# A change to a kernel

A Trainium2 kernel in Tile for eight cores. Each change is traced through the code before it is run; then its result is given, and at the end why.

## The inputs

From the reference program:

~~~python
D_MODEL = 1024
BATCH = 1
SEQ = 512
DEPTH = 2
HEAD_DIM = 64
GRID_W = 64
NEG_INF = -1e30
MLA_HEADS = 4
MLA_NOPE = 64
MLA_ROPE = 32
MLA_V = 64
Q_LORA = 256
KV_LORA = 128
ROPE_THETA = 10000.0
Q_BLOCK = 128
SWA_HEADS = 4
SWA_KV_HEADS = 2
SWA_HALF = 128
NA_HEADS = 4
NA_KH_MAX = 8
NA_KW = 16
DIL_CONFIGS = ((128, 1), (512, 4), (2048, 16))
DIL_GROUPS = 3
DIL_HEADS = 4
T5_BUCKETS = 32
T5_MAX_DIST = 1024
T5_HEADS = SWA_HEADS + DIL_GROUPS * DIL_HEADS
N_BRANCH = 4
BRANCH_W = 256
D_FF = 4 * D_MODEL
PLE_DIM = 256
SPLIT_WIDTHS = (Q_LORA, KV_LORA, MLA_ROPE,
                SWA_HEADS * HEAD_DIM, SWA_KV_HEADS * HEAD_DIM, SWA_KV_HEADS * HEAD_DIM,
                3 * NA_HEADS * HEAD_DIM, 3 * DIL_GROUPS * DIL_HEADS * HEAD_DIM,
                N_BRANCH * D_MODEL)
IN_COLS = sum(SPLIT_WIDTHS)
kernel_name = 'hybrid_gated_parallel_encoder'
_drawn_inputs = setup_float32
def setup_float32(seed: int = 0) -> dict:
    key = jax.random.key(0)
    ks = jax.random.split(key, 22)
    beta = (8 * DEPTH) ** -0.25
    def nrm(k, shape, scale):
        return jax.random.normal(k, shape, jnp.float32) * scale
    L = DEPTH
    return {
        'x': nrm(ks[0], (BATCH, SEQ, D_MODEL), 1.0),
        'p': nrm(ks[1], (DEPTH, BATCH, SEQ, PLE_DIM), 1.0),
        'ln_emb_g': 1.0 + nrm(ks[2], (D_MODEL,), 0.02),
        'ln_emb_b': nrm(ks[3], (D_MODEL,), 0.02),
        'rel_bias': nrm(ks[4], (T5_BUCKETS, T5_HEADS), 0.2),
        'w_in': nrm(ks[5], (L, D_MODEL, IN_COLS), D_MODEL ** -0.5),
        'mla_q_norm': 1.0 + nrm(ks[6], (L, Q_LORA), 0.02),
        'mla_w_uq': nrm(ks[7], (L, Q_LORA, MLA_HEADS * (MLA_NOPE + MLA_ROPE)), Q_LORA ** -0.5),
        'mla_kv_norm': 1.0 + nrm(ks[8], (L, KV_LORA), 0.02),
        'mla_w_ukv': nrm(ks[9], (L, KV_LORA, MLA_HEADS * (MLA_NOPE + MLA_V)), KV_LORA ** -0.5),
        'swa_sink': nrm(ks[10], (L, SWA_HEADS), 1.0),
        'na_rpb': nrm(ks[11], (L, NA_HEADS, 2 * NA_KH_MAX - 1, 2 * NA_KW - 1), 0.2),
        'w_branch': nrm(ks[12], (L, N_BRANCH, BRANCH_W, D_MODEL), BRANCH_W ** -0.5),
        'w_out': nrm(ks[13], (L, D_MODEL, D_MODEL), beta * D_MODEL ** -0.5),
        'ln1_g': 1.0 + nrm(ks[14], (L, D_MODEL), 0.02),
        'ln1_b': nrm(ks[15], (L, D_MODEL), 0.02),
        'w_ff1': nrm(ks[16], (L, D_MODEL, D_FF), beta * D_MODEL ** -0.5),
        'w_ff2': nrm(ks[17], (L, D_FF, D_MODEL), beta * D_FF ** -0.5),
        'w_ple': nrm(ks[18], (L, PLE_DIM, D_MODEL), beta * PLE_DIM ** -0.5),
        'w_ple_gate': nrm(ks[19], (L, D_MODEL, D_MODEL), D_MODEL ** -0.5),
        'ln2_g': 1.0 + nrm(ks[20], (L, D_MODEL), 0.02),
        'ln2_b': nrm(ks[21], (L, D_MODEL), 0.02),
    }
def setup_float32(seed=0):
    import zlib
    import numpy as np
    out = dict(_drawn_inputs(seed))
    spreads = {}
    factors = {'ln_emb_g': 2.865,
     'ln_emb_b': 2.749,
     'rel_bias': 8.0,
     'mla_q_norm': 8.0,
     'mla_kv_norm': 8.0,
     'swa_sink': 64.0,
     'na_rpb': 7.831}
    for name, (base, spread) in spreads.items():
        noise = np.random.default_rng([zlib.crc32(name.encode()), seed]).standard_normal(out[name].shape)
        drawn = base * np.exp(spread * noise) if base else spread * noise
        out[name] = jnp.asarray(drawn.astype(out[name].dtype))
    for name, factor in factors.items():
        out[name] = (out[name] * factor).astype(out[name].dtype)
    return out
def setup_inputs():
    return {k: jnp.asarray(v).astype(jnp.bfloat16) for k, v in setup_float32(0).items()}
~~~

## The kernel

This version passes the check below. Parts that the changes do not touch are left out, as marked.

~~~python
import numpy as np
from concourse import bass, mybir
BF = mybir.dt.bfloat16
F32 = mybir.dt.float32
F16 = mybir.dt.float16
ALU = mybir.AluOpType
ACT = mybir.ActivationFunctionType
AX = mybir.AxisListType
G8 = [list(range(8))]
C8 = ("core_a", "core_b", "hbm")
ALPHA = 4.0 ** 0.25
NEG = -1e30
def input_shard_spec():
    return {
        "x": (None, C8, None),
        "w_branch": (None, None, None, C8),
        "w_ff1": (None, None, C8),
        "w_ff2": (None, C8, None),
        "w_ple": (None, None, C8),
        "w_ple_gate": (None, None, C8),
    }
def _bf16(a):
    import ml_dtypes
    return np.ascontiguousarray(a).astype(ml_dtypes.bfloat16)
def _bucket(rel):
    n = np.abs(rel)
    big = 8 + (np.log(np.maximum(n, 1).astype(np.float32) / np.float32(8)) / np.float32(np.log(128.0)) * np.float32(8)).astype(np.int32)
    big = np.minimum(big, 15)
    return np.where(rel > 0, 16, 0) + np.where(n < 8, n, big)
def _tables():
# ... lines 31 to 50 left out
    st = np.clip(c - 8, 0, 48)
    okc = (c[None, :] >= st[:, None]) & (c[None, :] < st[:, None] + 16)
    nm = np.where(okc, 0.0, NEG)
    na = np.zeros((2, 128, 512), np.float32)
    na[0] = np.tile(nm, (2, 8))
# ... lines 56 to 71 left out
    rt = np.zeros((2, 128, 512), np.float32)
# ... lines 73 to 80 left out
def kernel(tc, ins, outs):
# ... lines 82 to 85 left out
    na_d = nc.inline_tensor(_bf16(na_np), name="tbl_na")
    fl_d = nc.inline_tensor(fl_np, name="tbl_fl")
    cs_d = nc.inline_tensor(np.ascontiguousarray(cs_np.astype(np.float32)), name="tbl_cs")
    rt_d = nc.inline_tensor(rt_np, name="tbl_rt")
# ... lines 90 to 95 left out
    eye_d = nc.inline_tensor(_bf16(eye_np), name="tbl_eye")
    tq_d = nc.dram_tensor("toep", [8, 1024], BF)
    pid = nc.sync.partition_id()
    par = nc.sync.snap(pid % 2)
# ... lines 100 to 102 left out
    def B(v, lo, hi):
        return v.with_bounds(min_val=lo, max_val=hi)
    def sel(a, b):
        return nc.sync.snap(B(a + par * B(b - a, -8000, 8000), 0, 7900))
# ... lines 107 to 117 left out
    with contextlib.ExitStack() as es:
        cp = es.enter_context(tc.sbuf_pool(name="const", bufs=1))
        wp = es.enter_context(tc.sbuf_pool(name="wts", bufs=1))
        ap = es.enter_context(tc.sbuf_pool(name="acts", bufs=1))
        tp = es.enter_context(tc.sbuf_pool(name="tmp", bufs=2))
        pp = es.enter_context(tc.psum_pool(name="ps", bufs=1))
        def psum(tag, shape=(128, 512), dt=F32):
            return pp.tile(list(shape), dt, tag=tag, name=tag, bufs={"m": 2, "s": 3, "o": 2, "g": 1}[tag])
        dma = nc.sync.dma_start
        adma = nc.scalar.dma_start
        es.enter_context(tc.manual_schedule(engines={mybir.EngineType.PE}))
        V, S, T = nc.vector, nc.scalar, nc.tensor
        SYNC = mybir.DependencyInfo(mybir.DependencyClass.Sync, mybir.DependencyReason.DATA)
        def ldma(out, in_, after=None):
            d = nc.sync.dma_start(out=out, in_=in_)
            if after is not None:
                tc.add_manual_dep(d.ins, after.ins.name, SYNC, reason="hold the load back")
            return d
        def allgather(dst, src, pattern="R p f -> S p R f"):
            with tc.collective(replica_groups=G8, shared_outs=[dst], sems=1) as cc:
                (recv,) = cc.sems
                inc = cc.remote_dma_broadcast_einops(dst, src, remote_sem=recv, repeat=pattern)
                cc.wait_inc(recv, inc, acquire=[dst])
        def alltoall(dst, src, pattern="R p S f -> S p R f"):
            with tc.collective(replica_groups=G8, shared_outs=[dst], sems=1) as cc:
                (recv,) = cc.sems
                inc = cc.remote_dma_broadcast_einops(dst, src, remote_sem=recv, rearrange=pattern)
                cc.wait_inc(recv, inc, acquire=[dst])
        xt = ap.tile([64, 1024], BF, name="xt", tag="bigD")
        dma(xt[:], ins["x"][0, :, :])
        cst_b = cp.tile([128, 768], BF, name="cst_b")
        adma(cst_b[:, 0:256], eye_d[:, 0:256])
        I, J = cst_b[:, 0:128], cst_b[:, 128:256]
        mmask = cst_b[:, 256:768]
        lnrE = cp.tile([16, 128], BF, name="lnrE")
        for j, nm in enumerate(("ln_emb_g", "ln_emb_b")):
            adma(lnrE[8 * j : 8 * j + 8, :], ins[nm][:].rearrange("(a b) -> a b", b=128))
        lnr = cp.tile([64, 128], BF, name="lnr")
        for j, nm in enumerate(("ln1_g", "ln1_b", "ln2_g", "ln2_b")):
            adma(lnr[16 * j : 16 * j + 16, :], ins[nm][:, :].rearrange("l (a b) -> (l a) b", b=128))
        scr = cp.tile([128, 8], F32, name="scr")
        nc.gpsimd.memset(scr[:], 1.0)
        def warm(func, after=None):
            S.activation(scr[0:1, 0:1], scr[0:1, 1:2] if after is None else after, func, scale=0.0)
        warm(ACT.Sqrt)
        fl = cp.tile([128, 8], F32, name="fl")
        dma(fl[:], fl_d[bass.ds(pid, 1), :, :].rearrange("o p f -> (o p) f"))
        fA, fB, fB8, fS, penA, penB = (fl[:, i : i + 1] for i in range(6))
        mhalf = cp.tile([128, 1], F32, name="mhalf")
        nc.gpsimd.memset(mhalf[:], -0.5)
        ones = cp.tile([128, 128], BF, name="ones")
        nc.gpsimd.memset(ones[:], 1.0)
        onem = cp.tile([128, 128], BF, name="onem")
        nc.gpsimd.memset(onem[:], 1.0 / 1024)
        W = []
        for l in range(2):
# ... lines 174 to 177 left out
            ):
                w[nm] = wp.tile(shp, BF, name=f"w{nm}{l}")
            W.append(w)
        def wcols(l, off, n):
            return ins["w_in"][l, :, bass.ds(off, n)].rearrange("(k p) c -> p k c", p=128)
        def load_x(l, after=None):
            w = W[l]
            w["x"] = wp.tile([128, 8, 448], BF, name=f"wx{l}", tag="wx")
            ldma(w["x"][:, :, 0:416], ins["w_in"][l, :, 0:416].rearrange("(k p) c -> p k c", p=128), after)
            nc.gpsimd.tensor_copy(w["x"][:, :, 416:432], w["x"][:, :, 400:416])
            nc.gpsimd.tensor_copy(w["x"][:, :, 432:448], w["x"][:, :, 384:400])
        def load_proj(l, after=None, names=("q", "k", "qk0", "v")):
            w = W[l]
            for nm, n in (("qk0", 128), ("q", 128), ("k", 128), ("v", 192)):
                if nm not in names:
                    continue
                w[nm] = wp.tile([128, 8, n], BF, name=f"w{nm}{l}", tag=f"w{nm}")
            for nm, parts in (("q", ("q1", "q2")), ("k", ("k1", "k2")), ("qk0", ("q0", "k0")), ("v", ("v0", "v1", "v2"))):
                if nm not in names:
                    continue
                for j, o in enumerate(parts):
                    ldma(w[nm][:, :, j * 64 : j * 64 + 64], wcols(l, offs[o], 64), after)
        def load_mla(l, after=None):
            w = W[l]
            ldma(w["gq"][:], ins["mla_q_norm"][l, :].rearrange("(k p) -> p k", p=128), after)
            ldma(w["gkv"][:], ins["mla_kv_norm"][l, :].rearrange("(k p) -> p k", p=128), after)
            ldma(w["uq"][:, :, 0:96], ins["mla_w_uq"][l, :, bass.ds(hh * 96, 96)].rearrange("(k p) c -> p k c", p=128), after)
            nc.gpsimd.tensor_copy(w["uq"][:, :, 96:112], w["uq"][:, :, 80:96])
            nc.gpsimd.tensor_copy(w["uq"][:, :, 112:128], w["uq"][:, :, 64:80])
            ldma(w["ukv"][:], ins["mla_w_ukv"][l, :, bass.ds(hh * 128, 128)], after)
            nc.gpsimd.tensor_scalar(w["uq"][:], w["uq"][:], fA, None, op0=ALU.mult)
            nc.gpsimd.tensor_scalar(w["ukv"][:, 0:64], w["ukv"][:, 0:64], fA, None, op0=ALU.mult)
        def load_gates(l, after=None):
            W[l]["g"] = wp.tile([128, 8, 4, 128], BF, name=f"wg{l}", tag="wg")
            for n in range(4):
                ldma(W[l]["g"][:, :, n, :], wcols(l, pid * 128 + (4000 + 1024 * n), 128), after)
        def load_br(l, after=None):
            wb = ins["w_branch"]
            for n, (half, slot) in enumerate(((0, 0), (1, 0), (1, 1), (0, 2))):
                ldma(W[l]["br"][half * 64 : half * 64 + 64, slot, :, :], wb[l, n, :, :].rearrange("(h p) c -> p h c", p=64), after)
        def load_o(l, after=None):
            W[l]["o"] = wp.tile([128, 8, 1024], BF, name=f"wo{l}", tag="wo")
            for j in range(2):
                ldma(W[l]["o"][:, 4 * j : 4 * j + 4, :], ins["w_out"][l, 512 * j : 512 * j + 512, :].rearrange("(k p) c -> p k c", p=128), after)
        def load_ff(l, after1=None, after2=None):
            w = W[l]
            for nm, shp in (("f1", [128, 8, 512]), ("f2", [128, 4, 1024]), ("pg", [128, 8, 128])):
                w[nm] = wp.tile(shp, BF, name=f"w{nm}{l}", tag=f"w{nm}")
            ldma(w["f1"][:], ins["w_ff1"][l, :, :].rearrange("(k p) c -> p k c", p=128), after1)
            ldma(w["pg"][:], ins["w_ple_gate"][l, :, :].rearrange("(k p) c -> p k c", p=128), after1)
            ldma(w["f2"][:], ins["w_ff2"][l, :, :].rearrange("(k p) c -> p k c", p=128), after2 or after1)
        rb = cp.tile([99, 4], BF, name="rb")
        nc.gpsimd.memset(rb[0:96, :], 0.0)
        dma(rb[96:99, :], rb_d[96:99, :])
        oht = ap.tile([99, 1024], BF, name="oht", tag="bigB")
# ... lines 233 to 239 left out
        nr = ap.tile([2, 1024], BF, name="nr", tag="res")
        nc.gpsimd.memset(nr[:], NEG)
        with nc.allow_non_contiguous_dma(reason="small relative bias table"):
# ... lines 243 to 247 left out
        csown = cp.tile([128, 64], F32, name="csown")
        dma(csown[64:128, :], cs_d[:, bass.ds(pid * 64, 64)])
        load_mla(0)
        sk = cp.tile([128, 2], BF, name="sk")
# ... lines 252 to 254 left out
        sink = cp.tile([128, 2, 3], F32, name="sink")
        nc.gpsimd.memset(sink[:], NEG)
        load_proj(0, None, ("q", "k", "qk0"))
        selt = cp.tile([128, 384], BF, name="selt")
        dma(selt[:], sel_d[bass.ds(par, 1), :, :].rearrange("o p f -> (o p) f"))
        selq, selk, fBI = selt[:, 0:128], selt[:, 128:256], selt[:, 256:384]
        rt = cp.tile([128, 512], F32, name="rt")
        dma(rt[:], rt_d[bass.ds(par, 1), :, :].rearrange("o p f -> (o p) f"))
        nam = ap.tile([128, 512], BF, name="nam", tag="nam")
        dma(nam[:], na_d[bass.ds(par, 1), :, :].rearrange("o p f -> (o p) f"))
        def bc(t, n, m, inner):
            a = t.unsqueeze(2) if inner else t.unsqueeze(1)
            return a.to_broadcast([128, n, m])
        lncE = cp.tile([128, 16], F32, name="lncE")
        lnc = cp.tile([128, 64], F32, name="lnc")
        hall = ap.tile([128, 8, 512], F16, name="hall")
        hall4 = hall[:].rearrange("p k (r t) -> p k r t", t=64)
        def spin(n, rhs=None):
            d = psum("g")
            for _ in range(n):
                T.matmul(d[:], lhsT=J, rhs=mmask if rhs is None else rhs, start=True, stop=True)
        def layernorm(z, g, b, name, split=True, send=True, mid=None, warm_pe=True, post=None):
            zz = tp.tile([128, 512], BF, name="zz", bufs=1)
            S.activation(zz[:, 0:256], z[:, 0:256], ACT.Square)
            V.tensor_tensor(zz[:, 256:512], z[:, 256:512], z[:, 256:512], op=ALU.mult)
            st = psum("s")
            st2 = psum("s")
            for k in range(8):
                T.matmul(st[:, 0:64], lhsT=onem[:], rhs=z[:, k * 64 : k * 64 + 64], start=(k == 0), stop=(k == 7))
            for k in range(8):
                T.matmul(st2[:, 0:64], lhsT=onem[:], rhs=zz[:, k * 64 : k * 64 + 64], start=(k == 0), stop=(k == 7))
            if mid:
                mid()
            elif warm_pe:
                spin(8)
            mean = tp.tile([128, 64], F32, name="mean")
            V.tensor_copy(mean[:], st[:, 0:64])
            msq = tp.tile([128, 64], F32, name="msq")
            V.scalar_tensor_tensor(msq[:], st[:, 0:64], 1.0, mean[:], op0=ALU.mult, op1=ALU.mult)
            var = tp.tile([128, 64], F32, name="var")
            V.scalar_tensor_tensor(var[:], st2[:, 0:64], 1e-5, msq[:], op0=ALU.add, op1=ALU.subtract)
            rs = tp.tile([128, 64], F32, name="rs")
            V.tensor_scalar(var[:], var[:], 1e-5, None, op0=ALU.max)
            S.activation(rs[:], var[:], ACT.Sqrt)
            z3 = z[:].rearrange("p (k t) -> p k t", t=64)
            zc = tp.tile([128, 8, 64], F32, name="zc", bufs=1)
            V.tensor_tensor(zc[:], z3, bc(mean[:], 8, 64, False), op=ALU.subtract)
            V.reciprocal(rs[:], rs[:])
            V.tensor_tensor(zc[:, 5:8], zc[:, 5:8], bc(rs[:], 3, 64, False), op=ALU.mult)
            V.tensor_tensor(zc[:, 0:5], zc[:, 0:5], bc(rs[:], 5, 64, False), op=ALU.mult)
            h = ap.tile([128, 8, 64], F16, name=name, tag="h", bufs=2)
            KD = 5
            t_ = tp.tile([128, KD, 64], F32, name="lnt", bufs=1)
            lo = None
            u_ = h
            if split:
                u_ = tp.tile([128, 8, 64], F32, name="lnu", bufs=1)
            for k in range(KD, 8):
                S.activation(u_[:, k, :], zc[:, k, :], ACT.Identity, scale=g[:, k : k + 1], bias=b[:, k : k + 1])
            V.tensor_tensor(t_[:], zc[:, 0:KD], bc(g[:, 0:KD], KD, 64, True), op=ALU.mult)
            V.tensor_tensor(u_[:, 0:KD], t_[:], bc(b[:, 0:KD], KD, 64, True), op=ALU.add)
            if split:
                V.tensor_copy(h[:, 0:KD], u_[:, 0:KD])
                S.activation(h[:, KD:8], u_[:, KD:8], ACT.Copy)
                lo = tp.tile([128, 8, 64], F16, name="hlo", bufs=1)
                V.tensor_tensor(lo[:, 0:KD], u_[:, 0:KD], h[:, 0:KD], op=ALU.subtract)
                V.tensor_tensor(lo[:, KD:8], u_[:, KD:8], h[:, KD:8], op=ALU.subtract)
            hv = h[:].rearrange("p k t -> p (k t)")
            if send:
                allgather(hall4, h[:], "R p k t -> S p k R t")
            if post:
                spin(2, hv)
                post()
            elif not split and warm_pe:
                spin(10, hv)
            return hv, lo
        hk_ = []
        def toeplitz_rows():
            lnp = psum("s", [128, 16], BF)
            T.transpose(lnp[:, 0:16], lnrE[:, :], I[0:16, 0:16])
            V.tensor_copy(lncE[:], lnp[:, 0:16])
            trow = ap.tile([4, 1024], BF, name="trow", tag="bigC")
            for c in range(2):
                cs_ = slice(c * 512, c * 512 + 512)
                tps = psum("o")
                T.matmul(tps[0:4, :], lhsT=rb[:], rhs=oht[:, cs_], start=True, stop=True)
                S.activation(trow[:, cs_], tps[0:4, :], ACT.Copy)
                V.scalar_tensor_tensor(trow[0:2, cs_], nr[:, cs_], penB[0:2], tps[0:2, :], op0=ALU.add, op1=ALU.max)
            nc.gpsimd.dma_start(tq_d[0:4, :], trow[:, :])
            hank = ap.tile([128, 4, 896], BF, name="hank", tag="bigD")
            nc.gpsimd.dma_start(hank[:], bass.AP(tq_d, 0, [[1, 128], [1024, 4], [1, 896]]))
            hk_.append(hank)
        xps = psum("m", [128, 512], BF)
        for k in range(8):
            T.transpose(xps[:, k * 64 : k * 64 + 64], xt[:, k * 128 : k * 128 + 128], I[0:64, 0:64])
        zx = ap.tile([128, 512], BF, name="zx", tag="z")
        V.tensor_copy(zx[:], xps[:])
        with tc.high_priority():
            h, hlo = layernorm(zx, lncE[:, 0:8], lncE[:, 8:16], "hE", mid=toeplitz_rows)
        for l in range(2):
            V.tensor_scalar(sink[:, l, 1:2], sk[:, l : l + 1], fA, penB, op0=ALU.mult, op1=ALU.add)
        I16 = cp.tile([128, 128], F16, name="I16")
        nc.gpsimd.tensor_copy(I16[:], I)
        bias = [None] * 4
        def bias_table(u):
            hank = hk_[0]
            bt = cp.tile([128, 4, 512], BF, name=f"bias{u}")
            for i in range(4):
                bp = psum("oog"[i % 3])
                T.matmul(bp[:], lhsT=J, rhs=hank[:, (2, 3, 0, 1)[u], 384 - 128 * i : 896 - 128 * i], start=True, stop=(u < 2))
                if u >= 2:
                    T.matmul(bp[:], lhsT=I, rhs=nam[:], start=False, stop=True)
                if u == 1 and i % 2:
                    V.tensor_copy(bt[:, i, :], bp[:])
                else:
                    S.activation(bt[:, i, :], bp[:], ACT.Copy)
            bias[u] = bt
        q0h = ap.tile([128, 512], F16, name="q0h")
        q0l = ap.tile([128, 512], F16, name="q0l")
        k0h = ap.tile([128, 512], F16, name="k0h")
        k0l = ap.tile([128, 512], F16, name="k0l")
        q1p = ap.tile([128, 512], F16, name="q1p")
        q2p = ap.tile([128, 512], F16, name="q2p")
        vt = ap.tile([128, 4, 3, 65], F16, name="vt")
        xn = ap.tile([128, 4, 64], F32, name="xn")
        yn = ap.tile([128, 13, 64], F16, name="yn")
        mxb = ap.tile([128, 4, 128], F16, name="mxb")
        k1p = ap.tile([128, 512], F16, name="k1p")
        k2p = ap.tile([128, 512], F16, name="k2p")
        k0m = ap.tile([128, 512], F16, name="k0m")
        es_ = ap.tile([128, 4, 3], F32, name="es")
# ... lines 386 to 390 left out
        zer = cp.tile([128, 128], BF, name="zer")
        nc.gpsimd.memset(zer[:], 0.0)
        ms = ap.tile([128, 2, 64], F32, name="ms")
        yt1 = ap.tile([128, 512], F16, name="yt1")
        yt2 = ap.tile([128, 512], F16, name="yt2")
        mrecv = ap.tile([128, 8, 64], F16, name="mrecv")
        precv = ap.tile([128, 8, 64], F16, name="precv")
        pw = []
        pts = {}
        def ple_load(l, after):
            pts[l] = ap.tile([128, 4, 256], BF, name=f"pt{l}", tag="pt")
            ldma(pts[l][:], ins["p"][l, 0, :, :].rearrange("(i q) c -> q i c", q=128), after)
            ldma(W[l]["ple"][:], ins["w_ple"][l, :, :].rearrange("(k p) c -> p k c", p=128), after)
        def ple_table(l):
            pT = ap.tile([128, 2, 512], BF, name="pT", tag="ff")
            for k in range(2):
                ptp = psum("go"[k], [128, 512], BF)
                for i in range(4):
                    T.transpose(ptp[:, i * 128 : i * 128 + 128], pts[l][:, i, k * 128 : k * 128 + 128], I)
                if k:
                    V.tensor_copy(pT[:, k, :], ptp[:])
                else:
                    S.activation(pT[:, k, :], ptp[:], ACT.Copy)
            pwp = psum("o")
            for k in range(2):
                T.matmul(pwp[:], lhsT=W[l]["ple"][:, k, :], rhs=pT[:, k, :], start=(k == 0), stop=(k == 1))
            pwt = cp.tile([128, 512], F16, name=f"pw{l}")
            S.activation(pwt[:], pwp[:], ACT.Copy, scale=0.5)
            pw.append(pwt)
        for l in range(2):
            w = W[l]
            def hk(k):
                return hall[:, k, :]
            def htok(k, i):
                return hall[:, k, i * 128 : i * 128 + 128]
            with tc.high_priority():
# ... lines 427 to 433 left out
                csq = tp.tile([128, 192], BF, name="csq")
# ... lines 435 to 438 left out
                rka = tp.tile([128, 64], F32, name="rka")
                rkb = tp.tile([128, 64], F32, name="rkb")
# ... lines 441 to 446 left out
                msr = tp.tile([128, 2, 64], F32, name="msr", bufs=1)
                S.activation(msr[:], ms[:], ACT.Sqrt)
                warm(ACT.Exp, msr[0:1, 0, 0:1])
                V.reciprocal(msr[:], msr[:])
                gq = (w["gq"][:, 0:1], w["gq"][:, 1:2], w["gkv"][:])
                for c in range(3):
                    V.scalar_tensor_tensor(xn[:, c, :], cps[:, c * 64 : c * 64 + 64], gq[c], msr[:, c // 2, :], op0=ALU.mult, op1=ALU.mult)
                xg = tp.tile([128, 2, 4, 64], F16, name="xg", bufs=1)
                S.activation(xg[:, 0], xn[:], ACT.Copy)
                V.tensor_tensor(xg[:, 1], xn[:], xg[:, 0], op=ALU.subtract)
                xall = ap.tile([128, 8, 512], F16, name="xall", tag="bigA")
                allgather(xall[:].rearrange("p a (r t) -> p a r t", t=64), xg[:].rearrange("p e a t -> p (e a) t"), "R p a t -> S p a R t")
            tg = {}
            gps = {}
            def gate(n, k0=0, k1=8):
                if k0 == 0:
                    gps[n] = psum("g")
                gp = gps[n]
                for k in range(k0, k1):
                    T.matmul(gp[:], lhsT=w["g"][:, k, n, :], rhs=hk(k), start=(k == 0), stop=(k == 7))
                if k1 < 8:
                    return
                t = ap.tile([128, 512], F16, name=f"tg{n}")
                S.activation(t[:], gp[:], ACT.Tanh, scale=0.5)
                tg[n] = t
# ... lines 472 to 474 left out
            mx = tp.tile([128, 4, 3], F32, name="mx", bufs=1)
            def span(u, i):
                return (max(0, i - 1) * 128, min(4, i + 2) * 128) if u == 1 else (0, 512)
            def rowmax(u, blocks=range(4)):
                qt, kt_ = qk[u][0]
                for i in blocks:
                    a, b = span(u, i)
                    s_ = psum("s")
                    T.matmul(s_[:, a:b], lhsT=qt[krows[u], i * 128 : i * 128 + 128], rhs=kt_[krows[u], a:b], start=True, stop=True)
                    js = tp.tile([128, 512], BF, name="js")
                    V.tensor_tensor_reduce(js[:, a:b], s_[:, a:b], bias[bs[u]][:, i, a:b], 1.0, sink[:, l, u : u + 1], ALU.add, ALU.max, mx[:, i, 2 - u : 3 - u])
# ... lines 486 to 496 left out
            def qk0(k0, k1):
                for k in range(k0, k1):
                    r_ = T.matmul(xps[:], lhsT=w["qk0"][:, k, :], rhs=hk(k), start=(k == 0), stop=(k == 7))
                return r_
            xo = tp.tile([128, 512], F16, name="xo", bufs=1)
            if l == 0:
                xlast = qk0(0, 8)
                S.activation(xo[:], xps[:], ACT.Copy)
                lnp2 = psum("s", [128, 64], BF)
                T.transpose(lnp2[:], lnr[:, :], I[0:64, 0:64])
                V.tensor_copy(lnc[:], lnp2[:])
                bias_table(1)
                rowmax(1, (0, 1))
                bias_table(2)
                rowmax(1, (2, 3))
            else:
                qk0(0, 4)
                rowmax(1, (0, 1, 2))
                xlast = qk0(4, 8)
                S.activation(xo[:], xps[:], ACT.Copy)
                rowmax(1, (3,))
            if l == 0:
                load_proj(0, xlast, ("v",))
                ldma(cst_b[:, 256:768], eye_d[:, 256:768], xlast)
                load_gates(0, xlast)
                load_br(0, xlast)
                load_o(0, xlast)
                load_ff(0, xlast)
                ple_load(0, xlast)
            else:
                load_gates(1, xlast)
                load_o(1, xlast)
                load_ff(1, xlast)
                ple_load(1, xlast)
            rowmax(2, (0, 1))
            with tc.high_priority():
                uqp = psum("m")
                T.matmul(uqp[:], lhsT=selq, rhs=xo[:], start=True, stop=False)
                for n_, (e, k) in enumerate(((0, 0), (0, 1), (1, 0), (1, 1))):
                    T.matmul(uqp[:], lhsT=w["uq"][:, k, :], rhs=xall[:, 4 * e + k, :], start=False, stop=(n_ == 3))
# ... lines 537 to 540 left out
                qf = tp.tile([128, 512], F32, name="qf", bufs=1)
# ... lines 542 to 546 left out
            tl = tp.tile([128, 512], F16, name="tl", bufs=1)
            nc.gpsimd.tensor_copy(k0l[64:128, :], xall[64:128, 7, :])
            nc.gpsimd.tensor_copy(k0m[64:96, :], xall[64:96, 3, :])
            nc.gpsimd.tensor_tensor(q0l[0:64, :], qf[0:64, :], q0h[0:64, :], op=ALU.subtract)
            nc.gpsimd.tensor_tensor(tl[64:128, :], qf[64:128, :], q0h[64:128, :], op=ALU.subtract)
            rowmax(2, (2, 3))
            if l == 0:
                bias_table(0)
            vown = tp.tile([128, 4, 64], F16, name="vown", bufs=1)
            for i2 in range(2):
                vps = psum("o")
                for e in range(2):
                    for k in range(8):
                        vlast = T.matmul(vps[:, e * 192 : e * 192 + 192], lhsT=htok(k, 2 * i2 + e), rhs=w["v"][:, k, :], start=(k == 0), stop=(k == 7))
                vv = vps[:, 0:384].rearrange("p (e u c) -> p e u c", e=2, u=3)
                S.activation(vown[:, 2 * i2 : 2 * i2 + 2, :], vv[:, :, 0, :], ACT.Copy, scale=fB)
                S.activation(vt[:, 2 * i2 : 2 * i2 + 2, 1:3, 0:64], vv[:, :, 1:3, :], ACT.Copy)
                rowmax(0, (2 * i2, 2 * i2 + 1))
            if l == 0:
                load_x(1, vlast)
                load_proj(1, vlast)
                load_mla(1, vlast)
                load_br(1, vlast)
# ... lines 570 to 572 left out
            vx = tp.tile([128, 256], F16, name="vx", bufs=1)
            S.activation(vx[:], vup[:, 0:256], ACT.Copy, scale=fA)
            nc.gpsimd.tensor_tensor(vt[:, :, 0, 0:64], vx[:].rearrange("p (i c) -> p i c", i=4), vown[:], op=ALU.add)
            gate(0)
            if l == 0:
                bias_table(3)
            mb = tp.tile([128, 4], F32, name="mb")
            V.reduce_max(mb[:], mx[:], axis=AX.X)
            mt = tp.tile([128, 4, 3], F32, name="mt")
# ... lines 582 to 598 left out
            ah = ap.tile([128, 512], F32, name=f"ah{l}", tag="ah", bufs=2)
            nc.gpsimd.tensor_scalar(ah[:], h, ALPHA, None, op0=ALU.mult)
            PTa = ap.tile([128, 3, 4, 512], F16, name="PTa", tag="bigD")
            y2all = ap.tile([128, 8, 512], F16, name="y2all", tag="bigC")
            y1all = ap.tile([128, 8, 512], F16, name="y1all", tag="bigB")
# ... lines 604 to 606 left out
            def tiles(hf, j, u):
                return [i for i in (2 * hf, 2 * hf + 1) if u != 1 or abs(i - j) <= 1]
            def scores(hf, j, u):
                ti = tiles(hf, j, u)
                if not ti:
                    return
                jb = slice(j * 128, j * 128 + 128)
                a, b = ti[0] * 128, ti[-1] * 128 + 128
                s_ = psum("s")
                for n_, (qt, kt_) in enumerate(qk[u]):
                    T.matmul(s_[:, 0 : b - a], lhsT=kt_[:, jb], rhs=qt[:, a:b], start=(n_ == 0), stop=False)
                for i in ti:
                    T.matmul(s_[:, i * 128 - a : i * 128 - a + 128], lhsT=bias[bs[u]][:, i, jb], rhs=I, start=False, stop=(i == ti[-1]))
                S.activation(PTa[:, u, j, a:b], s_[:, 0 : b - a], ACT.Exp)
            def pv(hf, j):
                for i in (2 * hf, 2 * hf + 1):
                    for u in (1, 2, 0):
                        if i in tiles(hf, j, u):
                            T.matmul(opv[hf][:, i % 2, u, :], lhsT=PTa[:, u, j, i * 128 : i * 128 + 128], rhs=vt[:, j, u, :], start=False, stop=(j == 3 and i % 2 == 1 and u == 0))
            def normalise(hf):
                hs = slice(2 * hf, 2 * hf + 2)
                den = tp.tile([128, 2, 3], F32, name="den")
                V.tensor_tensor(den[:], opv[hf][:, :, :, 64], es_[:, hs, :], op=ALU.add)
                ds = tp.tile([128, 2], F32, name="ds")
                V.reduce_sum(ds[:], den[:], axis=AX.X)
                V.tensor_scalar(ds[:], ds[:], fB, None, op0=ALU.mult)
                f3 = tp.tile([128, 2, 3], F32, name="f3")
                V.scalar_tensor_tensor(f3[:], den[:], fA, ds[:].unsqueeze(2).to_broadcast([128, 2, 3]), op0=ALU.mult, op1=ALU.add)
                V.reciprocal(f3[:], f3[:])
                V.tensor_tensor(ynv[:, hs], opv[hf][:, :, :, 0:64], f3[:].unsqueeze(3).to_broadcast([128, 2, 3, 64]), op=ALU.mult)
# ... lines 637 to 656 left out
            for hf in range(2):
                o = psum("o")
                T.matmul(o[:, 0:390], lhsT=zer[:], rhs=mmask[:, 0:390], start=True, stop=False)
                opv[hf] = o[:, 0:390].rearrange("p (i u c) -> p i u c", i=2, u=3)
                for j in range(4):
                    scores(hf, j, 1)
                    scores(hf, j, 2)
                    if pend:
# ... lines 665 to 676 left out
            bps = {}
            def branch(hf, group, tags):
                for n, tg_ in zip(group, tags):
                    bps[n] = psum(tg_)
                for hd in range(4):
                    for n in group:
                        src, half, slot, odd = where[n]
                        rows = slice(half * 64, half * 64 + 64)
                        T.matmul(bps[n][:, 0:256], lhsT=w["br"][rows, slot, hd, :], rhs=src[rows, 2 * hd + odd, hf * 256 : hf * 256 + 256], start=(hd == 0), stop=(hd == 3))
            def gated(n, hf):
                gb = tp.tile([128, 256], F16, name="gb", bufs=3)
                V.scalar_tensor_tensor(gb[:], tg[n][:, hf * 256 : hf * 256 + 256], 1.0, bps[n][:, 0:256], op0=ALU.add, op1=ALU.mult)
                return gb
            def addto(x, y, o_):
                V.tensor_tensor(o_, x[:], y[:], op=ALU.add)
            acc = ap.tile([128, 512], F16, name="accf")
            def summed(a, b, o_=None):
                if o_ is None:
                    t = tp.tile([128, 256], F16, name="acc", bufs=2)
                    o_ = t[:]
                V.tensor_tensor(o_, a, b, op=ALU.add)
                return o_
            branch(0, (2, 3), "mm")
            a2 = gated(2, 0)[:]
            gate(1)
            branch(0, (1, 0), "ss")
            a2 = summed(a2, gated(1, 0)[:])
            a2 = summed(a2, gated(0, 0)[:])
            gate(3)
            summed(a2, gated(3, 0)[:], acc[:, 0:256])
            branch(1, (1, 0), "so")
            a2 = summed(gated(1, 1)[:], gated(0, 1)[:])
            branch(1, (2, 3), "mm")
            a2 = summed(a2, gated(2, 1)[:])
            summed(a2, gated(3, 1)[:], acc[:, 256:512])
            warm(ACT.Sqrt, acc[0:1, 0:1])
            alltoall(mrecv[:], acc[:].rearrange("p (s t) -> p s t", t=64))
            ple_table(l)
            spin(2, acc[:])
            z = ap.tile([128, 512], F16, name="z1", tag="z")
# ... lines 717 to 725 left out
            ah1 = ap.tile([128, 512], F32, name=f"ah1{l}", tag="ah", bufs=2)
            nc.gpsimd.tensor_scalar(ah1[:], h1, ALPHA, None, op0=ALU.mult)
            f = ap.tile([128, 4, 512], BF, name="ff")
            for c in range(4):
# ... lines 730 to 734 left out
                rl = tp.tile([128, 512], BF, name="rl")
                S.activation(rl[:], fp[:], ACT.Relu)
                V.tensor_tensor(f[:, c, :], rl[:], rl[:], op=ALU.mult)
            if l == 0:
                pass
# ... lines 740 to 742 left out
            pgt = tp.tile([128, 512], F16, name="pgt", bufs=1)
            S.activation(pgt[:], pgp[:], ACT.Tanh, scale=0.5)
            warm(ACT.Sqrt, pgt[0:1, 0:1])
            ple = tp.tile([128, 8, 64], F16, name="ple", bufs=1)
            V.scalar_tensor_tensor(ple[:].rearrange("p s t -> p (s t)"), pgt[:], 1.0, pw[l][:], op0=ALU.add, op1=ALU.mult)
            alltoall(precv[:], ple[:])
            res = ap.tile([128, 512], F32, name=f"res{l}", tag="res")
            nc.gpsimd.tensor_tensor(res[:], ah1[:], precv[:].rearrange("p k t -> p (k t)"), op=ALU.add)
            z2 = ap.tile([128, 512], F16, name="z2", tag="z")
            pieces = ((0, 4), (4, 6), (6, 8))
            frs = []
            for n_, (k0, k1) in enumerate(pieces):
                nk = k1 - k0
                fo = ap.tile([128, 8, nk, 64], F16, name=f"fo{n_}", tag=("bigA", "bigD", "ot")[n_])
# ... lines 757 to 765 left out
                frecv = ap.tile([128, 8, nk * 64], F16, name=f"frecv{n_}", tag=("bigB", "bigC", "pt")[n_])
# ... lines 767 to 775 left out
        oall = wp.tile([64, 2, 8, 512], BF, name="oall", tag="wo")
        ot = ap.tile([64, 2, 512], BF, name="ot")
# ... lines 778 to 793 left out
~~~

## The check

Each version is built for the chip and then run in the instruction-level simulator with its race detector on. The run must end, and the outputs must be finite and agree with the reference within bounds. A version can fail by a data race, a semaphore race, a deadlock, NaN or inf, wrong values, a read of memory that it has not written, or a refusal by the build. The simulator fills memory that was never written with NaN and refuses most reads of bytes that still belong to an earlier tile. Tile gives a tile its slot at its first write; tiles of one tag take their slots in the order in which the code first writes them, while other ready work may be reordered; a deadlock over slots is found when the kernel is built.

## Change 1, to the kernel above

~~~diff
--- before.py
+++ after.py
@@ -152,14 +152,12 @@
         lnrE = cp.tile([16, 128], BF, name="lnrE")
         for j, nm in enumerate(("ln_emb_g", "ln_emb_b")):
             adma(lnrE[8 * j : 8 * j + 8, :], ins[nm][:].rearrange("(a b) -> a b", b=128))
-        lnr = cp.tile([64, 128], BF, name="lnr")
-        for j, nm in enumerate(("ln1_g", "ln1_b", "ln2_g", "ln2_b")):
-            adma(lnr[16 * j : 16 * j + 16, :], ins[nm][:, :].rearrange("l (a b) -> (l a) b", b=128))
         scr = cp.tile([128, 8], F32, name="scr")
         nc.gpsimd.memset(scr[:], 1.0)
         def warm(func, after=None):
             S.activation(scr[0:1, 0:1], scr[0:1, 1:2] if after is None else after, func, scale=0.0)
         warm(ACT.Sqrt)
+        lnr = cp.tile([64, 128], BF, name="lnr")
         fl = cp.tile([128, 8], F32, name="fl")
         dma(fl[:], fl_d[bass.ds(pid, 1), :, :].rearrange("o p f -> (o p) f"))
         fA, fB, fB8, fS, penA, penB = (fl[:, i : i + 1] for i in range(6))
@@ -255,13 +253,13 @@
         sink = cp.tile([128, 2, 3], F32, name="sink")
         nc.gpsimd.memset(sink[:], NEG)
         load_proj(0, None, ("q", "k", "qk0"))
+        for j, nm in enumerate(("ln1_g", "ln1_b", "ln2_g", "ln2_b")):
+            dma(lnr[16 * j : 16 * j + 16, :], ins[nm][:, :].rearrange("l (a b) -> (l a) b", b=128))
         selt = cp.tile([128, 384], BF, name="selt")
         dma(selt[:], sel_d[bass.ds(par, 1), :, :].rearrange("o p f -> (o p) f"))
         selq, selk, fBI = selt[:, 0:128], selt[:, 128:256], selt[:, 256:384]
         rt = cp.tile([128, 512], F32, name="rt")
-        dma(rt[:], rt_d[bass.ds(par, 1), :, :].rearrange("o p f -> (o p) f"))
         nam = ap.tile([128, 512], BF, name="nam", tag="nam")
-        dma(nam[:], na_d[bass.ds(par, 1), :, :].rearrange("o p f -> (o p) f"))
         def bc(t, n, m, inner):
             a = t.unsqueeze(2) if inner else t.unsqueeze(1)
             return a.to_broadcast([128, n, m])
@@ -287,18 +285,17 @@
                 mid()
             elif warm_pe:
                 spin(8)
-            mean = tp.tile([128, 64], F32, name="mean")
-            V.tensor_copy(mean[:], st[:, 0:64])
             msq = tp.tile([128, 64], F32, name="msq")
-            V.scalar_tensor_tensor(msq[:], st[:, 0:64], 1.0, mean[:], op0=ALU.mult, op1=ALU.mult)
+            S.activation(msq[:], st[:, 0:64], ACT.Square)
             var = tp.tile([128, 64], F32, name="var")
             V.scalar_tensor_tensor(var[:], st2[:, 0:64], 1e-5, msq[:], op0=ALU.add, op1=ALU.subtract)
             rs = tp.tile([128, 64], F32, name="rs")
-            V.tensor_scalar(var[:], var[:], 1e-5, None, op0=ALU.max)
+            vi = V.tensor_scalar(var[:], var[:], 1e-5, None, op0=ALU.max)
             S.activation(rs[:], var[:], ACT.Sqrt)
             z3 = z[:].rearrange("p (k t) -> p k t", t=64)
             zc = tp.tile([128, 8, 64], F32, name="zc", bufs=1)
-            V.tensor_tensor(zc[:], z3, bc(mean[:], 8, 64, False), op=ALU.subtract)
+            zi = V.tensor_tensor(zc[:], z3, bc(st[:, 0:64], 8, 64, False), op=ALU.subtract)
+            tc.add_manual_dep(zi.ins, vi.ins.name, SYNC, reason="variance first")
             V.reciprocal(rs[:], rs[:])
             V.tensor_tensor(zc[:, 5:8], zc[:, 5:8], bc(rs[:], 3, 64, False), op=ALU.mult)
             V.tensor_tensor(zc[:, 0:5], zc[:, 0:5], bc(rs[:], 5, 64, False), op=ALU.mult)
@@ -329,10 +326,11 @@
                 spin(10, hv)
             return hv, lo
         hk_ = []
-        def toeplitz_rows():
+        def ln_rows():
             lnp = psum("s", [128, 16], BF)
             T.transpose(lnp[:, 0:16], lnrE[:, :], I[0:16, 0:16])
             V.tensor_copy(lncE[:], lnp[:, 0:16])
+        def toeplitz_rows():
             trow = ap.tile([4, 1024], BF, name="trow", tag="bigC")
             for c in range(2):
                 cs_ = slice(c * 512, c * 512 + 512)
@@ -341,7 +339,7 @@
                 S.activation(trow[:, cs_], tps[0:4, :], ACT.Copy)
                 V.scalar_tensor_tensor(trow[0:2, cs_], nr[:, cs_], penB[0:2], tps[0:2, :], op0=ALU.add, op1=ALU.max)
             nc.gpsimd.dma_start(tq_d[0:4, :], trow[:, :])
-            hank = ap.tile([128, 4, 896], BF, name="hank", tag="bigD")
+            hank = ap.tile([128, 4, 896], BF, name="hank", tag="bigC")
             nc.gpsimd.dma_start(hank[:], bass.AP(tq_d, 0, [[1, 128], [1024, 4], [1, 896]]))
             hk_.append(hank)
         xps = psum("m", [128, 512], BF)
@@ -350,25 +348,30 @@
         zx = ap.tile([128, 512], BF, name="zx", tag="z")
         V.tensor_copy(zx[:], xps[:])
         with tc.high_priority():
-            h, hlo = layernorm(zx, lncE[:, 0:8], lncE[:, 8:16], "hE", mid=toeplitz_rows)
+            h, hlo = layernorm(zx, lncE[:, 0:8], lncE[:, 8:16], "hE", mid=ln_rows)
+        toeplitz_rows()
         for l in range(2):
             V.tensor_scalar(sink[:, l, 1:2], sk[:, l : l + 1], fA, penB, op0=ALU.mult, op1=ALU.add)
         I16 = cp.tile([128, 128], F16, name="I16")
         nc.gpsimd.tensor_copy(I16[:], I)
         bias = [None] * 4
-        def bias_table(u):
+        def bias_table(u, tags="oog"):
             hank = hk_[0]
             bt = cp.tile([128, 4, 512], BF, name=f"bias{u}")
             for i in range(4):
-                bp = psum("oog"[i % 3])
+                bp = psum(tags[i % len(tags)])
                 T.matmul(bp[:], lhsT=J, rhs=hank[:, (2, 3, 0, 1)[u], 384 - 128 * i : 896 - 128 * i], start=True, stop=(u < 2))
                 if u >= 2:
                     T.matmul(bp[:], lhsT=I, rhs=nam[:], start=False, stop=True)
-                if u == 1 and i % 2:
+                if u == 3 or (u == 1 and i % 2):
                     V.tensor_copy(bt[:, i, :], bp[:])
                 else:
                     S.activation(bt[:, i, :], bp[:], ACT.Copy)
+                yield
             bias[u] = bt
+        def run(g):
+            for _ in g:
+                pass
         q0h = ap.tile([128, 512], F16, name="q0h")
         q0l = ap.tile([128, 512], F16, name="q0l")
         k0h = ap.tile([128, 512], F16, name="k0h")
@@ -407,10 +410,7 @@
                 ptp = psum("go"[k], [128, 512], BF)
                 for i in range(4):
                     T.transpose(ptp[:, i * 128 : i * 128 + 128], pts[l][:, i, k * 128 : k * 128 + 128], I)
-                if k:
-                    V.tensor_copy(pT[:, k, :], ptp[:])
-                else:
-                    S.activation(pT[:, k, :], ptp[:], ACT.Copy)
+                S.activation(pT[:, k, :], ptp[:], ACT.Copy)
             pwp = psum("o")
             for k in range(2):
                 T.matmul(pwp[:], lhsT=W[l]["ple"][:, k, :], rhs=pT[:, k, :], start=(k == 0), stop=(k == 1))
@@ -447,10 +447,11 @@
                 msr = tp.tile([128, 2, 64], F32, name="msr", bufs=1)
                 S.activation(msr[:], ms[:], ACT.Sqrt)
                 warm(ACT.Exp, msr[0:1, 0, 0:1])
-                V.reciprocal(msr[:], msr[:])
+                msi = tp.tile([128, 2, 64], F32, name="msi", bufs=1)
+                V.reciprocal(msi[:], msr[:])
                 gq = (w["gq"][:, 0:1], w["gq"][:, 1:2], w["gkv"][:])
                 for c in range(3):
-                    V.scalar_tensor_tensor(xn[:, c, :], cps[:, c * 64 : c * 64 + 64], gq[c], msr[:, c // 2, :], op0=ALU.mult, op1=ALU.mult)
+                    V.scalar_tensor_tensor(xn[:, c, :], cps[:, c * 64 : c * 64 + 64], gq[c], msi[:, c // 2, :], op0=ALU.mult, op1=ALU.mult)
                 xg = tp.tile([128, 2, 4, 64], F16, name="xg", bufs=1)
                 S.activation(xg[:, 0], xn[:], ACT.Copy)
                 V.tensor_tensor(xg[:, 1], xn[:], xg[:, 0], op=ALU.subtract)
@@ -498,37 +499,41 @@
                 for k in range(k0, k1):
                     r_ = T.matmul(xps[:], lhsT=w["qk0"][:, k, :], rhs=hk(k), start=(k == 0), stop=(k == 7))
                 return r_
+            def mid_loads():
+                if l == 0:
+                    ldma(nam[:], na_d[bass.ds(par, 1), :, :].rearrange("o p f -> (o p) f"), xlast)
+                    ldma(rt[:], rt_d[bass.ds(par, 1), :, :].rearrange("o p f -> (o p) f"), xlast)
+                    load_proj(0, xlast, ("v",))
+                    ldma(cst_b[:, 256:768], eye_d[:, 256:768], xlast)
+                    load_gates(0, xlast)
+                    load_br(0, xlast)
+                    load_o(0, xlast)
+                    load_ff(0, xlast)
+                    ple_load(0, xlast)
+                else:
+                    load_gates(1, xlast)
+                    load_o(1, xlast)
+                    load_ff(1, xlast)
+                    ple_load(1, xlast)
             xo = tp.tile([128, 512], F16, name="xo", bufs=1)
             if l == 0:
                 xlast = qk0(0, 8)
+                mid_loads()
                 S.activation(xo[:], xps[:], ACT.Copy)
                 lnp2 = psum("s", [128, 64], BF)
                 T.transpose(lnp2[:], lnr[:, :], I[0:64, 0:64])
                 V.tensor_copy(lnc[:], lnp2[:])
-                bias_table(1)
+                run(bias_table(1))
                 rowmax(1, (0, 1))
-                bias_table(2)
+                run(bias_table(2))
                 rowmax(1, (2, 3))
             else:
                 qk0(0, 4)
                 rowmax(1, (0, 1, 2))
                 xlast = qk0(4, 8)
+                mid_loads()
                 S.activation(xo[:], xps[:], ACT.Copy)
                 rowmax(1, (3,))
-            if l == 0:
-                load_proj(0, xlast, ("v",))
-                ldma(cst_b[:, 256:768], eye_d[:, 256:768], xlast)
-                load_gates(0, xlast)
-                load_br(0, xlast)
-                load_o(0, xlast)
-                load_ff(0, xlast)
-                ple_load(0, xlast)
-            else:
-                load_gates(1, xlast)
-                load_o(1, xlast)
-                load_ff(1, xlast)
-                ple_load(1, xlast)
-            rowmax(2, (0, 1))
             with tc.high_priority():
                 uqp = psum("m")
                 T.matmul(uqp[:], lhsT=selq, rhs=xo[:], start=True, stop=False)
@@ -549,24 +554,20 @@
             nc.gpsimd.tensor_copy(k0m[64:96, :], xall[64:96, 3, :])
             nc.gpsimd.tensor_tensor(q0l[0:64, :], qf[0:64, :], q0h[0:64, :], op=ALU.subtract)
             nc.gpsimd.tensor_tensor(tl[64:128, :], qf[64:128, :], q0h[64:128, :], op=ALU.subtract)
+            rowmax(2, (0, 1))
+            if l == 0:
+                run(bias_table(0))
             rowmax(2, (2, 3))
-            if l == 0:
-                bias_table(0)
             vown = tp.tile([128, 4, 64], F16, name="vown", bufs=1)
             for i2 in range(2):
                 vps = psum("o")
                 for e in range(2):
                     for k in range(8):
-                        vlast = T.matmul(vps[:, e * 192 : e * 192 + 192], lhsT=htok(k, 2 * i2 + e), rhs=w["v"][:, k, :], start=(k == 0), stop=(k == 7))
+                        T.matmul(vps[:, e * 192 : e * 192 + 192], lhsT=htok(k, 2 * i2 + e), rhs=w["v"][:, k, :], start=(k == 0), stop=(k == 7))
+                    rowmax(0, ((0, 1), (2,), (3,), ())[2 * i2 + e])
                 vv = vps[:, 0:384].rearrange("p (e u c) -> p e u c", e=2, u=3)
                 S.activation(vown[:, 2 * i2 : 2 * i2 + 2, :], vv[:, :, 0, :], ACT.Copy, scale=fB)
                 S.activation(vt[:, 2 * i2 : 2 * i2 + 2, 1:3, 0:64], vv[:, :, 1:3, :], ACT.Copy)
-                rowmax(0, (2 * i2, 2 * i2 + 1))
-            if l == 0:
-                load_x(1, vlast)
-                load_proj(1, vlast)
-                load_mla(1, vlast)
-                load_br(1, vlast)
             vup = psum("g")
             for i in range(4):
                 T.matmul(vup[:, i * 64 : i * 64 + 64], lhsT=xall[:, 2, i * 128 : i * 128 + 128], rhs=w["ukv"][:, 64:128], start=True, stop=True)
@@ -574,8 +575,6 @@
             S.activation(vx[:], vup[:, 0:256], ACT.Copy, scale=fA)
             nc.gpsimd.tensor_tensor(vt[:, :, 0, 0:64], vx[:].rearrange("p (i c) -> p i c", i=4), vown[:], op=ALU.add)
             gate(0)
-            if l == 0:
-                bias_table(3)
             mb = tp.tile([128, 4], F32, name="mb")
             V.reduce_max(mb[:], mx[:], axis=AX.X)
             mt = tp.tile([128, 4, 3], F32, name="mt")
@@ -654,6 +653,7 @@
                     cc.wait_inc(r2, i2_, acquire=[y2all[64:128, :, hc]])
                     cc.wait_inc(r1, i1_, acquire=[y1all[:, :, hc]])
             pend = None
+            late = bias_table(3, "g") if l == 0 else iter(())
             for hf in range(2):
                 o = psum("o")
                 T.matmul(o[:, 0:390], lhsT=zer[:], rhs=mmask[:, 0:390], start=True, stop=False)
@@ -661,6 +661,8 @@
                 for j in range(4):
                     scores(hf, j, 1)
                     scores(hf, j, 2)
+                    if (hf, j) != (0, 0):
+                        next(late, None)
                     if pend:
                         pv(*pend)
                         if pend == (0, 3):
@@ -692,23 +694,25 @@
             acc = ap.tile([128, 512], F16, name="accf")
             def summed(a, b, o_=None):
                 if o_ is None:
-                    t = tp.tile([128, 256], F16, name="acc", bufs=2)
+                    t = tp.tile([128, 256], F16, name="acc", bufs=3)
                     o_ = t[:]
                 V.tensor_tensor(o_, a, b, op=ALU.add)
                 return o_
+            gate(3)
             branch(0, (2, 3), "mm")
-            a2 = gated(2, 0)[:]
+            a0 = gated(2, 0)[:]
+            a0 = summed(a0, gated(3, 0)[:])
             gate(1)
-            branch(0, (1, 0), "ss")
-            a2 = summed(a2, gated(1, 0)[:])
-            a2 = summed(a2, gated(0, 0)[:])
-            gate(3)
-            summed(a2, gated(3, 0)[:], acc[:, 0:256])
-            branch(1, (1, 0), "so")
-            a2 = summed(gated(1, 1)[:], gated(0, 1)[:])
+            branch(0, (0, 1), "ss")
+            a0 = summed(a0, gated(0, 0)[:])
+            b1 = gated(1, 0)
             branch(1, (2, 3), "mm")
-            a2 = summed(a2, gated(2, 1)[:])
-            summed(a2, gated(3, 1)[:], acc[:, 256:512])
+            a1 = gated(2, 1)[:]
+            summed(a0, b1[:], acc[:, 0:256])
+            a1 = summed(a1, gated(3, 1)[:])
+            branch(1, (0, 1), "so")
+            a1 = summed(a1, gated(0, 1)[:])
+            summed(a1, gated(1, 1)[:], acc[:, 256:512])
             warm(ACT.Sqrt, acc[0:1, 0:1])
             alltoall(mrecv[:], acc[:].rearrange("p (s t) -> p s t", t=64))
             ple_table(l)
@@ -736,7 +740,10 @@
                 S.activation(rl[:], fp[:], ACT.Relu)
                 V.tensor_tensor(f[:, c, :], rl[:], rl[:], op=ALU.mult)
             if l == 0:
-                pass
+                load_x(1, ff_first)
+                load_proj(1, ff_first)
+                load_mla(1, ff_first)
+                load_br(1, ff_first)
             pgp = psum("g")
             for k in range(8):
                 T.matmul(pgp[:], lhsT=w["pg"][:, k, :], rhs=hk(k), start=(k == 0), stop=(k == 7))
~~~

### Trace

**Step 1. The diff, hunk by hunk.**
- `lnr`: tile kept, its four loads move from the ACT queue to the SP queue, after `load_proj(0, ...)`.
- `rt`, `nam`: tiles kept, loads move into `mid_loads`.
- `layernorm`: `mean` dropped; `msq` is a ScalarE Square of `st` (PSUM tag "s"); `zc` subtracts `st` directly; manual edge from `zi` to `vi`.
- `toeplitz_rows` is split; `ln_rows` is the new `mid`; `hank` goes from tag bigD to bigC.
- `bias_table` becomes a generator with `tags`; `run` drains it.
- `ple_table`: both copies on ScalarE.
- `msi` replaces the in-place reciprocal.
- `mid_loads` collects the loads held on `xlast`.
- - `rowmax(2, ...)`, `bias_table(0)` and `rowmax(0, ...)` move; the layer-1 loads leave their place after the v loop, and `vlast` is dropped from the loop.
- `bias_table(3, "g")` is stepped inside the attention loop.
- Gate and branch order changes; "acc" gets 3 bufs.
- Layer-1 loads are held on `ff_first`.

**Step 2. `lnr`, `rt`, `nam`: written before read?** `lnr` is read by `T.transpose(lnp2[:], lnr[:, :], I[0:64, 0:64])` in layer 0, after its four DMAs of 16 rows (0, 16, 32, 48) fill 64 rows. `nam` is first read in `bias_table(2)`, and `mid_loads()` stands just after `xlast = qk0(0, 8)`, ahead of `run(bias_table(1))`. `xlast` is a local of `kernel` assigned before the call, so the closure finds it. The `rt` reads must lie in the left-out lines; the rotation of `qf` (537 to 546) follows `mid_loads`, while the own-token rotation has `csown`. Can a hold on `xlast` form a cycle? `qk0` reads `w["qk0"]` and `hall` only, neither loaded by `mid_loads`.

**Step 3. `layernorm` reading `st` from two engines.** ScalarE reads `st` for `msq`, VectorE for `zc`: same bank. The Trainium skill says reads by two engines of one bank and quadrant collide too. The chain is: `msq` (ACT) is read by `var`, `var` by `vi`, and `tc.add_manual_dep(zi.ins, vi.ins.name, SYNC, ...)` puts `zi` behind `vi`. The argument order is that of `ldma`, where the first instruction is the one held. So `zi` cannot begin until `msq` has completed. `var` reads `st2`, another bank.

Operands: `zi` has one PSUM tensor, `st`, and one SBUF tensor, `z3`; VectorE's limit is one PSUM input. `bc(st[:, 0:64], 8, 64, False)` gives [128, 8, 64], matching `z3`. ScalarE may read PSUM. Columns 0:64 were all written by the accumulation closing at k=7. The value is E[z]² as before, and the max with 1e-5 stays.

Does `st` held longer starve tag "s" (3 slots)? With `mid=ln_rows`: `st`, `st2`, `lnp` take all three. `zi` needs no PE work later than the `st2` matmuls, so `st` is always freed; a later `mid` at worst waits.

**Step 4. `ln_rows` and `toeplitz_rows`.** `lncE` is written in `mid`, before the gain reads it. `toeplitz_rows()` runs straight after and sets `hk_` before any `bias_table`. It reads `rb`, `oht`, `nr`, `penB`, all written above. The next users of tags bigB and res, `y1all` and `res0`, come far later.

**Step 5. `hank` in bigC, one slot.** First-write order in the code: `trow`, `hank`, `y2all` (l=0), `frecv1`, and so on. `hank`'s DMA needs `trow` free; `trow`'s last reader is `nc.gpsimd.dma_start(tq_d[0:4, :], trow[:, :])`, on which `hank` already depends through `tq_d`. Sizes: `hank` is 4·896·2 = 7168 bytes, `y2all` 8192, so the slot does not grow. Highest index in `tq_d`: 127 + 3072 + 895 = 4094, inside four rows.

The question is whether `y2all` must be written while `hank` still has readers. Steps of `late`: (0,0) is skipped; (0,1) i=0; (0,2) i=1; (0,3) i=2; (1,0) i=3. Hence the last `hank` matmul is emitted at (1,0), before `if pend:`. There `pend` is (0,3), and `if pend == (0, 3):` comes after `pv`; the exchange of half 0 can therefore only follow `next(late, None)`. `exchange` itself is partly left out, but its acquire of `y2all[64:128, :, hc]` is the shown first arrival. PE order puts the fourth piece ahead of `pv(0,3)`, on which the sent data depends, so the slot wait does not turn round on itself. bigD now goes from `xt` to `PTa`; `xt`'s last reads are the first transposes.

**Step 6. Generator completion.** `bias[u] = bt` runs after the fourth yield, so a fifth `next` is required. The calls at (0,1), (0,2), (0,3), (1,0), (1,1), (1,2), (1,3) make seven; the fifth sets `bias[3]`. The `nam` addition for u≥2 with `hank` rows 0 and 1 makes tables 2 and 3 the per-layer pair; `bs` is left out. In the passing order table 3 was built after every `rowmax` of layer 0, so layer-0 row maxima did not use it, and the scores must use the same tables as those maxima. The others are drained by `run`: 1 before `rowmax(1)`, 2 before `rowmax(2)`, 0 before `rowmax(0)`.

**Step 7. Tag "g" for `late`.** One slot. `gate(0)` filled it and Tanh releases it; each piece is released by `V.tensor_copy(bt[:, i, :], bp[:])`, as u is 3. The copy waits only for its own matmuls. The accumulating `opv` bank is tag "o", untouched by `start=True` in "g".

**Step 8. The v loop.** (i2,e) = (0,0): `rowmax(0,(0,1))`; (0,1): (2,); (1,0): (3,); (1,1): (). All four rows are covered once. `rowmax` uses "s" banks, so its start leaves `vps` alone; the e=0 group is closed before e=1 starts in the same bank on other columns. `rowmax(2)` still covers 0 to 3, and `reduce_max` of `mx` follows all of them.

**Step 9. Branches.** `tg[3]` exists before `gated(3, 0)`, `tg[1]` before `gated(1, 0)`, `tg[0]` earlier. `bps[2]` and `bps[3]` are replaced for hf=1 only after both hf=0 `gated` calls; the same holds for 0 and 1. "gb" with 3 slots: #4 (b1) takes #1's, free after the first sum; #7 takes #4's, free after `summed(a0, b1[:], acc[:, 0:256])`. "acc": four partial sums, the fourth takes the first's slot, already read. Each half sums four products into its own 256 columns. Two row halves run together in different banks ("mm", "ss", "so").

**Step 10. Remaining places.** `msi` is written whole, [128,2,64], before the `xn` loop. `ple_table` on ScalarE reads whole banks. Space: `msi` +512, "acc" +512, `mean` −512: small growth. Layer-1 `wx`, `wq`, `wk`, `wv` loads come after all layer-0 readers, and before layer 1. `ff_first` must be bound in lines 730 to 734, which are left out; five lines are room enough for such a binding beside the matmuls, but it is not shown.

**Step 11. Weighing.** No fault was found. The riskiest access is `y2all` reusing `hank`'s slot while table 3 is built late; `if (hf, j) != (0, 0):` together with its place ahead of `if pend:` closes it. The second risk, two engines on `st`, is closed: Tile serializes a same-bank pair of two engines within a tile, and the manual edge orders this pair as well. Among what remains unseen are the `rt` reads, `bs`, `ff_first` and the start of `exchange`. The forecast is that the version will pass.

Verdict before the run: it passes the check (chance of passing: 83 in 100).

### Result

The version passed the check.

## Why change 1 passed

A near version read memory that it had not written, or went out of bounds:

~~~text
concourse.bass_interp.WorkerFailure: Worker process crashed during simulation: 1 (exit code 1), 2 (exit code 1), 3 (exit code 1), 5 (exit code 1), 6 (exit code 1), 7 (exit code 1), 8 (exit code 1)
Worker 1 raised RuntimeError: Attempt to read data for sbuf tensor nam_191 (id: 39) accessed memory that's uninitialized
(The other workers' errors are in this exception's `raised`, and on stderr.)
~~~

From that version to this one:

~~~diff
--- before.py
+++ after.py
@@ -500,7 +500,24 @@
                     r_ = T.matmul(xps[:], lhsT=w["qk0"][:, k, :], rhs=hk(k), start=(k == 0), stop=(k == 7))
                 return r_
+            def mid_loads():
+                if l == 0:
+                    ldma(nam[:], na_d[bass.ds(par, 1), :, :].rearrange("o p f -> (o p) f"), xlast)
+                    ldma(rt[:], rt_d[bass.ds(par, 1), :, :].rearrange("o p f -> (o p) f"), xlast)
+                    load_proj(0, xlast, ("v",))
+                    ldma(cst_b[:, 256:768], eye_d[:, 256:768], xlast)
+                    load_gates(0, xlast)
+                    load_br(0, xlast)
+                    load_o(0, xlast)
+                    load_ff(0, xlast)
+                    ple_load(0, xlast)
+                else:
+                    load_gates(1, xlast)
+                    load_o(1, xlast)
+                    load_ff(1, xlast)
+                    ple_load(1, xlast)
             xo = tp.tile([128, 512], F16, name="xo", bufs=1)
             if l == 0:
                 xlast = qk0(0, 8)
+                mid_loads()
                 S.activation(xo[:], xps[:], ACT.Copy)
                 lnp2 = psum("s", [128, 64], BF)
@@ -515,21 +532,7 @@
                 rowmax(1, (0, 1, 2))
                 xlast = qk0(4, 8)
+                mid_loads()
                 S.activation(xo[:], xps[:], ACT.Copy)
                 rowmax(1, (3,))
-            if l == 0:
-                ldma(nam[:], na_d[bass.ds(par, 1), :, :].rearrange("o p f -> (o p) f"), xlast)
-                ldma(rt[:], rt_d[bass.ds(par, 1), :, :].rearrange("o p f -> (o p) f"), xlast)
-                load_proj(0, xlast, ("v",))
-                ldma(cst_b[:, 256:768], eye_d[:, 256:768], xlast)
-                load_gates(0, xlast)
-                load_br(0, xlast)
-                load_o(0, xlast)
-                load_ff(0, xlast)
-                ple_load(0, xlast)
-            else:
-                load_gates(1, xlast)
-                load_o(1, xlast)
-                load_ff(1, xlast)
-                ple_load(1, xlast)
             with tc.high_priority():
                 uqp = psum("m")
~~~

The place most likely to break is the `nam` load. The change removes it from the prologue and holds it on `xlast`, so it must still be issued before the first reader, `T.matmul(bp[:], lhsT=I, rhs=nam[:], start=False, stop=True)`, which runs for `u >= 2`. In layer 0 that reader is reached through `run(bias_table(2))`.

The line that keeps it right is `mid_loads()` directly after `xlast = qk0(0, 8)`, ahead of `run(bias_table(1))` and `run(bias_table(2))`. Tile then sees the DMA's write of `nam` first and makes the matmul wait for it.

In the near version the same `ldma(nam[:], ...)` stood in the `if l == 0:` block after both branches, hence after `bias_table(2)` in the code. The matmul came first, so no write existed for it to depend on; the later DMA could only become a write after the read. The message says so: `nam_191` "accessed memory that's uninitialized". The rule comes from the code's trace order and from the message: a tile's reader waits only for writes traced before it.

In the kernel before the change, `dma(nam[:], ...)` in the prologue gave the protection. `rt` moves the same way, but its readers are not printed.

On a chip. No chip run of this version is shown, and a pass in the simulator leaves that open.

The trace in hindsight. Step 2 decided it: it names `bias_table(2)` as the first reader of `nam` and puts `mid_loads()` ahead of it, exactly the order the near version broke. Step 11 nevertheless ranks `y2all` over `hank` as riskiest, not this.

Step 9 holds in "#7 takes #4's": the `gb` tiles run branches 2, 3, 0, 1 of the first half, then 2, 3, 0, 1 of the second half, so b1 is #4 and #7 is `gated(0, 1)`. That much recounts correctly, and #4 is read by `summed(a0, b1[:], acc[:, 0:256])` before it. The `acc` count of four also holds, so step 9 is true. Step 10 is false in "reads whole banks": `ptp` is [128, 512] in BF, 1 KiB per partition, so each copy reads the whole tile but only half of a 2 KiB bank; the four transposes write all of that tile, and the conclusion stands.

Steps 2 (`rt`), 5 (`exchange`), 6 (`bs`) and 10 (`ff_first`) rested on left-out lines; the pass settles them for the simulator only.

To carry over. When a load is moved into a later, held-back block, find the first reader of that tile in code order and check that the load is still traced before it; a reader traced first has no write to wait for.
